# A change to a kernel

A Trainium2 kernel in Tile for eight cores. Each change is traced through the code before it is run; then its result is given, and at the end why.

## The inputs

From the reference program:

~~~python
D_MODEL = 2048
BATCH = 1
SEQ = 256
DEPTH = 1
CTX_LEN = 256
GRID_W = 64
EPS = 1e-6
N_MOD = 6
CONV_DIM = 2048
CONV_WIDTH = 31
DN_HEADS = 16
DN_DK = 128
DN_DV = 128
DN_QK = DN_HEADS * DN_DK
DN_V = DN_HEADS * DN_DV
SHORT_CONV = 5
CHUNK = 64
PEER_HEADS = 8
PEER_KEYS = 128
PEER_EXPERTS = PEER_KEYS * PEER_KEYS
PEER_QDIM = 256
PEER_HALF = PEER_QDIM // 2
PEER_TOPK = 16
PEER_BLOCK = 128
COL_GLU = 2 * CONV_DIM
COL_QKV = 2 * DN_QK + DN_V
COL_Z = DN_V
COL_AB = 4 * DN_HEADS
COL_BR = 2 * D_MODEL
IN_COLS = COL_GLU + COL_QKV + COL_Z + COL_AB + COL_BR
kernel_name = 'hybrid_conv_gdn_peer_prefix_dit'
_drawn_inputs = setup_float32
def setup_float32(seed: int = 0) -> dict:
    key = jax.random.key(0)
    ks = jax.random.split(key, 28)
    f32 = jnp.float32
    D = D_MODEL
    def nrm(k, shape, scale):
        return jax.random.normal(k, shape, f32) * scale
    dt = jnp.exp(jax.random.uniform(ks[14], (DEPTH, 2, DN_HEADS), f32,
                                    float(np.log(1e-3)), float(np.log(1e-1))))
    return {
        'x': nrm(ks[0], (BATCH, SEQ, D), 1.0),
        'c': nrm(ks[1], (BATCH, D), 1.0),
        'ctx': nrm(ks[2], (BATCH, CTX_LEN, D), 1.0),
        'c_ctx': nrm(ks[3], (D,), 1.0),
        'w_mod': nrm(ks[4], (DEPTH, D, N_MOD * D), 0.5 * D ** -0.5),
        'b_mod': nrm(ks[5], (DEPTH, N_MOD * D), 0.02),
        'norm1_g': 1.0 + nrm(ks[6], (DEPTH, D), 0.05),
        'norm2_g': 1.0 + nrm(ks[7], (DEPTH, D), 0.05),
        'w_in': nrm(ks[8], (DEPTH, D, IN_COLS), D ** -0.5),
        'conv_w': nrm(ks[9], (DEPTH, CONV_WIDTH, CONV_DIM), CONV_WIDTH ** -0.5),
        'conv_b': nrm(ks[10], (DEPTH, CONV_DIM), 0.02),
        'conv_ln_g': 1.0 + nrm(ks[11], (DEPTH, CONV_DIM), 0.05),
        'conv_ln_b': nrm(ks[12], (DEPTH, CONV_DIM), 0.02),
        'w_conv_out': nrm(ks[13], (DEPTH, CONV_DIM, D), CONV_DIM ** -0.5),
        'dn_short_w': nrm(ks[15], (DEPTH, SHORT_CONV, COL_QKV), SHORT_CONV ** -0.5),
        'dn_a_log': jnp.log(jax.random.uniform(ks[16], (DEPTH, 2, DN_HEADS), f32, 1.0, 16.0)),
        'dn_dt_bias': dt + jnp.log(-jnp.expm1(-dt)),
        'dn_norm_g': 1.0 + nrm(ks[17], (DEPTH, DN_DV), 0.05),
        'w_dn_out': nrm(ks[18], (DEPTH, DN_V, D), DN_V ** -0.5),
        'w_out': nrm(ks[19], (DEPTH, D, D), D ** -0.5),
        'peer_w_q': nrm(ks[20], (DEPTH, D, PEER_HEADS * PEER_QDIM), D ** -0.5),
        'peer_key1': nrm(ks[21], (DEPTH, PEER_HEADS, PEER_KEYS, PEER_HALF), PEER_HALF ** -0.5),
        'peer_key2': nrm(ks[22], (DEPTH, PEER_HEADS, PEER_KEYS, PEER_HALF), PEER_HALF ** -0.5),
        'peer_u': nrm(ks[23], (DEPTH, PEER_EXPERTS, D), D ** -0.5),
        'peer_v': nrm(ks[24], (DEPTH, PEER_EXPERTS, D), PEER_HEADS ** -0.5),
        'final_g': 1.0 + nrm(ks[25], (D,), 0.05),
    }
def setup_float32(seed=0):
    import zlib
    import numpy as np
    out = dict(_drawn_inputs(seed))
    spreads = {}
    factors = {'ctx': 3.62,
     'c_ctx': 5.771,
     'b_mod': 3.448,
     'norm1_g': 4.549,
     'norm2_g': 15.256,
     'conv_b': 37.259,
     'conv_ln_g': 40.247,
     'conv_ln_b': 64.0,
     'dn_norm_g': 7.417}
    for name, (base, spread) in spreads.items():
        noise = np.random.default_rng([zlib.crc32(name.encode()), seed]).standard_normal(out[name].shape)
        drawn = base * np.exp(spread * noise) if base else spread * noise
        out[name] = jnp.asarray(drawn.astype(out[name].dtype))
    for name, factor in factors.items():
        out[name] = (out[name] * factor).astype(out[name].dtype)
    return out
def setup_inputs():
    return {k: jnp.asarray(v).astype(jnp.bfloat16) for k, v in setup_float32(0).items()}
~~~

## The kernel

This version passes the check below. Parts that the changes do not touch are left out, as marked.

~~~python
import numpy as np
import ml_dtypes
import concourse.bass as bass
from concourse import mybir
from concourse.kernels.custom_comms.mesh import (
    tile_mesh_allgather_device,
    tile_mesh_alltoall_device,
)
BF = mybir.dt.bfloat16
F32 = mybir.dt.float32
U16 = mybir.dt.uint16
U32 = mybir.dt.uint32
F32R = mybir.dt.float32r
AF = mybir.ActivationFunctionType
ALU = mybir.AluOpType
AX = mybir.AxisListType
GROUPS = [list(range(8))]
EPS = 1e-6
KB = 1024
def input_shard_spec():
    return {}
def _const_tables():
# ... lines 23 to 48 left out
def kernel(tc, ins, outs):
# ... lines 50 to 55 left out
    V, S, P, T, G = nc.vector, nc.scalar, nc.tensor, nc.tensor, nc.gpsimd
    SY = nc.sync
    with tc.sbuf_pool(name="R", bufs=1) as RP, tc.sbuf_pool(name="M", bufs=1) as MP, tc.psum_pool(name="PS", bufs=1) as PP:
        def R(shape, dt, off, name):
            return RP.tile(shape, dt, name=name, offset=off)
        def M(shape, dt, name, tag=None, bufs=1):
            return MP.tile(shape, dt, name=name, tag=tag or name, bufs=bufs)
        def ps(name, shape=(128, 512), dt=F32, tag="mm", bufs=3):
            return PP.tile(list(shape), dt, name=name, tag=tag, bufs=bufs)
        def psm(name, shape=(128, 512), dt=F32):
            return ps(name, shape, dt, "mm", 2)
        def psg(name, shape=(128, 512), dt=F32):
            return ps(name, shape, dt, "gd", 4)
        def pst(name, shape=(128, 1024), dt=BF):
            return ps(name, shape, dt, "tr", 2)
        def par(ap, j):
            return ap.rearrange("p (c q) -> p q c", q=2)[:, j, :]
        def after(a, b):
            tc.add_manual_dep(a.ins, b.ins.name, mybir.DependencyInfo(mybir.DependencyClass.Sync, mybir.DependencyReason.DATA),
                              reason="load order")
# ... lines 76 to 83 left out
        S.dma_start(out=cb[:], in_=cb_d[:, 0:424])
        vr1 = M([64, 128], BF, "vr1", tag="vrow", bufs=3)
        S.dma_start(out=vr1[0:16, :], in_=ins["c"][0, :].rearrange("(k p) -> k p", p=128))
        S.dma_start(out=vr1[16:32, :], in_=ins["c_ctx"][:].rearrange("(k p) -> k p", p=128))
        S.dma_start(out=vr1[32:48, :], in_=ins["norm1_g"][0, :].rearrange("(k p) -> k p", p=128))
        S.dma_start(out=vr1[48:64, :], in_=ins["norm2_g"][0, :].rearrange("(k p) -> k p", p=128))
        vr2 = M([96, 128], BF, "vr2", tag="vrow", bufs=3)
        S.dma_start(out=vr2[:], in_=ins["b_mod"][0, :].rearrange("(k p) -> k p", p=128))
# ... lines 92 to 96 left out
        identf, tri0, tri1, ntri0, ntri1, onesf, samef = [cf[:, 128 * i:128 * (i + 1)] for i in range(7)]
# ... lines 98 to 126 left out
        st = {}
# ... lines 128 to 133 left out
        V.memset(mhalf[:], -0.5)
        def rsq(out, in_, scale, eps):
            n = out.shape[-1]
            V.tensor_scalar(out, in_, scale, eps, ALU.mult, ALU.add)
            return G.tensor_tensor(out, out, mhalf[:, 0:n], ALU.pow)
# ... lines 139 to 158 left out
        def h_half(pt, k2, c, a):
            xt = xc if c else xl
            for kk in range(2):
                k = 2 * k2 + kk
                oc = pt[:, kk * 256 + a * 128:kk * 256 + a * 128 + 128]
                for w in range(2):
                    P.matmul(oc, xt[:, a, k * 128:(k + 1) * 128], dgh[:, 2 * c + a, w, :], start=(w == 0), stop=(w == 1))
        def h_mm(k2, c, pool):
            pt = pool("ph")
            for a in range(2):
                h_half(pt, k2, c, a)
            return pt
        PEO = tc.manual_schedule(engines={mybir.EngineType.PE})
# ... lines 172 to 177 left out
        t_ = V.tensor_copy(vec1[:], pv[:, 0:64])
        after(t_, st["sq0"])
        bm = M([128, 96], F32, "bm")
        t_ = V.tensor_copy(bm[:], pv2[:, 0:96])
# ... lines 182 to 229 left out
        def h_ev(k2, c, pt):
            for kk in range(2):
                k = 2 * k2 + kk
                if c:
                    S.activation(hT[c][:, k, :], pt[:, kk * 256:(kk + 1) * 256], AF.Identity,
                                 scale=gn1[:, c, k:k + 1], bias=sh1[:, c, k:k + 1])
                else:
                    V.tensor_scalar(hT[c][:, k, :], pt[:, kk * 256:(kk + 1) * 256], gn1[:, c, k:k + 1],
                                    sh1[:, c, k:k + 1], ALU.mult, ALU.add)
# ... lines 239 to 243 left out
        def proj(out, s, j, c):
            for k in range(16):
                P.matmul(out, wsec[s][:, k, j * 128:(j + 1) * 128], hT[c][:, k, :], start=(k == 0), stop=(k == 15))
        so = [80 * KB]
        def SC(shape, dt, name):
            n = int(np.prod(shape[1:])) * (2 if dt == BF else 4)
            t = R(shape, dt, so[0], name)
            so[0] += (n + 31) // 32 * 32
            assert so[0] <= 112 * KB, so[0]
            return t
# ... lines 254 to 263 left out
        def proj_sec(s):
            for j in range(2):
                pp = psm("pj")
                nseg = 1 if s == "q" else 2
                for c in range(nseg):
                    proj(pp[:, c * 256:(c + 1) * 256], s, j, c)
                ev = pp[:, 0:nseg * 256].rearrange("p (c t) -> p c t", c=nseg)
                if j == 0:
                    V.tensor_copy(pads[s, j][:, :, 2:258], ev)
                else:
                    S.copy(pads[s, j][:, :, 2:258], ev)
        sqt = {}
        def conv_sec(s):
            n = 256 if s == "q" else 512
            si = "qkv".index(s)
            for j in range(2):
# ... lines 280 to 285 left out
                S.activation(th[:, 0:n], pp[:, 0:n], AF.Tanh, scale=0.5)
                V.scalar_tensor_tensor(convT[s][:, j, :], th[:, 0:n], 1.0, pp[:, 0:n], ALU.add, ALU.mult)
                if s == "v":
                    continue
                sqt[s, j] = M([128, 512], BF, "sq", tag="th2", bufs=2)
                S.activation(sqt[s, j][:, 0:n], convT[s][:, j, :], AF.Square)
        def norm_sec(s):
            nt = 2 if s == "q" else 4
            pss = psg("pss", (128, 8))
            for j in range(2):
                for a in range(nt):
                    P.matmul(pss[:, j * nt + a:j * nt + a + 1], sqt[s, j][:, a * 128:(a + 1) * 128], onesb[:, 0:1], start=True, stop=True)
            if s == "k":
                st["rkk"] = rsq(rk[:, 0:8], pss[:, 0:8], 1.0, 4 * EPS)
            else:
                st["rkq"] = rsq(rk[:, 8:12], pss[:, 0:4], 128.0, 512 * EPS)
        cdg = {}
        def cdiag(j):
# ... lines 304 to 307 left out
            for tap in range(31):
                dst = t[0][:, tap, :] if j else t[tap // 16][:, tap % 16, :]
                cdg[j, tap] = dst
                if (j and tap % 4) or (not j and tap % 2):
                    t_ = G.tensor_scalar(dst, ident, cw[:, j, tap:tap + 1], None, ALU.mult)
                    if j:
                        after(t_, st["rkq"])
                else:
                    V.tensor_scalar(dst, ident, cw[:, j, tap:tap + 1], None, ALU.mult)
# ... lines 317 to 329 left out
        for j in range(2):
            P.transpose(pv3[:, 8 + 8 * j:13 + 8 * j], par(vr4[:], j), ident[0:5, 0:5])
        own = M([128, 7], F32, "own")
        V.tensor_copy(own[:], pv3[:, 0:7])
        own2 = M([128, 10], F32, "own2")
        V.tensor_copy(own2[:].rearrange("p (v j) -> p j v", j=2), pv3[:, 8:24].rearrange("p (j v) -> p j v", j=2)[:, :, 0:5])
        for si, s in ((1, "k"), (2, "v"), (0, "q")):
            for j in range(2):
                for tap in range(5):
                    i = si * 2 + j
                    if s == "q":
                        S.activation(sdg[:, i * 5 + tap, :], ident, AF.Copy, scale=sw[:, i, tap:tap + 1])
                    else:
                        V.tensor_scalar(sdg[:, i * 5 + tap, :], ident, sw[:, i, tap:tap + 1], None, ALU.mult)
# ... lines 344 to 356 left out
        avf = av[:].rearrange("p (a d) h -> p a (d h)", a=4)
        V.tensor_tensor(avf, avf, dtb[:].rearrange("p d h -> p (d h)").unsqueeze(1).broadcast_to([128, 4, 4]), ALU.add)
        avx = av[:].rearrange("p a h -> p (a h)")
        sp1 = M([128, 16], F32, "sp1")
        V.scalar_tensor_tensor(sp1[:], avx, -1.0, avx, ALU.mult, ALU.min)
        S.activation(sp1[:], sp1[:], AF.Exp)
        S.activation(alg[:], alg[:], AF.Exp)
        S.activation(bv[:], bv[:], AF.Tanh, scale=0.5)
        S.activation(sp1[:], sp1[:], AF.Ln, bias=1.0)
        V.scalar_tensor_tensor(sp1[:], avx, 0.0, sp1[:], ALU.max, ALU.add)
        gg = M([128, 4, 4], F32, "gg")
        V.scalar_tensor_tensor(gg[:], sp1[:].rearrange("p (a e) -> p a e", a=4), -1.0,
                               alg[:].rearrange("p d h -> p (d h)").unsqueeze(1).broadcast_to([128, 4, 4]), ALU.mult, ALU.mult)
        nbet = M([128, 4, 4], F32, "nbet")
        V.tensor_scalar(nbet[:].rearrange("p a e -> p (a e)"), bv[:].rearrange("p a h -> p (a h)"), -0.5, -0.5, ALU.mult, ALU.add)
        hbet = M([128, 4, 4], F32, "hbet")
        V.tensor_scalar(hbet[:], nbet[:], -0.5, None, ALU.mult)
        rk = M([128, 12], F32, "rk")
        cdiag(0)
        proj_sec("v")
        pgc = psg("pgc", (128, 4, 4, 2))
        for d in range(2):
            P.matmul(pgc[:, :, 2 * d:2 * d + 2, 0], trif[d], gg[:, :, 2 * d:2 * d + 2], start=True, stop=True)
        P.matmul(pgc[:, :, :, 1], onesf, gg[:], start=True, stop=True)
        gc = M([128, 4, 4], F32, "gc")
        gl = M([128, 4, 4], F32, "gl")
# ... lines 383 to 414 left out
        def colw(nm, off, name, tag=None):
            t = R([128, 16, 256], BF, off, name) if off is not None else M([128, 16, 256], BF, name, tag=tag or name)
            SY.dma_start(out=t[:], in_=ins[nm][0, :, :].rearrange("(k p) c -> p k c", p=128)[:, :, bass.ds(pid * 256, 256)])
            return t
# ... lines 419 to 421 left out
        def wm2_load(m):
            st["wm2", m] = R([128, 16, 256], BF, (64 + 8 * (m % 2)) * KB, f"wm2_{m}")
            SY.dma_start(out=st["wm2", m][:], in_=wmod[:, :, bass.ds(pid * 256 + (m + 2) * 2048, 256)])
        ustg_off = {3: 64, 4: 68, 5: 72, 6: 76, 7: 8, 8: 12, 9: 16, 10: 20, 14: 8, 15: 12}
        def u_load(i, gate=None):
            n = uorder.index(i)
            if n in ustg_off:
                ustg[i] = R([128, 2048], BF, ustg_off[n] * KB, f"ustg{i}")
            else:
                ustg[i] = M([128, 2048], BF, "ustg", tag="stg", bufs=3)
            t_ = SY.dma_start(out=ustg[i][:], in_=utab[bass.ds(pid * 2048 + i * 128, 128), :])
            if gate is not None:
                after(t_, gate)
        wm2_load(0)
        wm2_load(1)
# ... lines 437 to 443 left out
        gn2 = M([128, 2], F32, "gn2")
        up = M([128, 2, 4, 94], BF, "up")
        G.memset(up[:], 0.0)
        zs = M([128, 2, 256], F32, "zs", tag="wab")
        brt = M([128, 2, 2, 256], BF, "brt")
        uc = M([128, 2, 256], F32, "uc", tag="dgh")
        def f_mod(m):
            if m % 2 == 0:
                st["pm2"] = psm("pm2", (128, 4))
            pm2 = st["pm2"]
            for j in range(2):
                c = (m % 2) * 2 + j
                for k in range(16):
                    P.matmul(pm2[:, c:c + 1], par(st["wm2", m][:, k, :], j),
                             scv[:, k, 0:1], start=(k == 0), stop=(k == 15))
                    yield 30
            if m < 2:
                wm2_load(m + 2)
            if m % 2:
                h = (m // 2) * 4
                V.scalar_tensor_tensor(mo2[:, h:h + 4], pm2[:], 0.5, own2[:, 2 + h:6 + h], ALU.mult, ALU.add)
            if m == 3:
                V.tensor_scalar(gt1[:], mo2[:, 0:2], 0.25, None, ALU.mult)
                V.scalar_tensor_tensor(gn2[:], mo2[:, 4:6], 1.0, own2[:, 0:2], ALU.add, ALU.mult)
        def f_proj(s, mid=None):
            pp = psm("pj2", (128, 2, 256))
            for j in range(2):
                for k in range(16):
                    if j == 0 and k == 8 and mid is not None:
                        mid()
                    P.matmul(pp[:, j, :], wsec[s][:, k, j * 128:(j + 1) * 128], hT[0][:, k, :], start=(k == 0), stop=(k == 15))
                    yield 125
            st["pp"] = pp
        def f_u(i):
            uT[i] = R([128, 8, 128, 2], BF, 48 * KB + 4 * KB * ((i + 4) % 16), f"uT{i}")
            up_ = ustg[i][:].bitcast(F32R)
            for hf in range(2):
                pt = (psg if st.get("late") else pst)("ptu", (128, 4, 128), F32)
                for k in range(4):
                    P.transpose(pt[:, k, :].bitcast(F32R), up_[:, (hf * 4 + k) * 128:(hf * 4 + k + 1) * 128], identf.bitcast(F32R))
                    yield 100
                dst = uT[i][:, hf * 4:(hf + 1) * 4, :, :].rearrange("p c e q -> p (c e q)")
                src = pt[:].rearrange("p c e -> p (c e)").bitcast(BF)
                if hf == 0 or i % 3 == 2:
                    t_ = V.tensor_copy(dst, src)
                    if "gate" in st:
                        after(t_, st["gate"])
                else:
                    S.copy(dst, src)
        def f_conv(j):
            pc_ = psm("pcv", (128, 4, 64))
            for tap in range(31):
                P.matmul(pc_[:], cdg[j, tap], up[:, j, :, tap:tap + 64], start=(tap == 0), stop=(tap == 30))
                yield 125
            S.activation(uc[:, j, :], pc_[:].rearrange("p r w -> p (r w)"), AF.Identity, bias=own[:, j:j + 1])
        uorder = [4, 5, 6, 7, 8, 9, 10, 11, 12, 13, 14, 15, 0, 1, 2, 3]
        def ln_stats(lsg):
            ls = M([128, 4], F32, "ls")
            V.tensor_reduce(ls[:], lsg[:].rearrange("p r f -> p f r"), AX.X, ALU.add)
            V.tensor_scalar(ls[:], ls[:], 1.0 / 2048, None, ALU.mult)
            lv = M([128, 4], F32, "lv")
            V.tensor_tensor(lv[:, 0:2], ls[:, 0:2], ls[:, 0:2], ALU.mult)
            V.tensor_tensor(lv[:, 0:2], ls[:, 2:4], lv[:, 0:2], ALU.subtract)
            V.tensor_scalar(lv[:, 0:2], lv[:, 0:2], 0.0, None, ALU.max)
            rsq(lv[:, 0:2], lv[:, 0:2], 1.0, EPS)
            V.scalar_tensor_tensor(lv[:, 2:4], ls[:, 0:2], -1.0, lv[:, 0:2], ALU.mult, ALU.mult)
            dgl = M([128, 4, 128], F32, "dgl", tag="th", bufs=2)
            st["lvp"] = V.tensor_tensor(dgl[:], identf.unsqueeze(1).broadcast_to([128, 4, 128]), lv[:].unsqueeze(2).broadcast_to([128, 4, 128]), ALU.mult)
            return dgl
        def u_step(n):
            while uorder[n] not in ustg:
                yield 10 ** 9
            yield from f_u(uorder[n])
            if n < 3:
                u_load(uorder[n + 11])
            elif n in (7, 8):
                u_load(uorder[n + 7])
            if n in (3, 5, 7, 9):
                st["d5"] = d5 = M([128, 4, 128], BF, "d5", tag="un", bufs=3)
                mv = st["m5g"][:].rearrange("p r f -> p (r f)")[:, (n - 3) * 2:(n - 3) * 2 + 4]
                G.tensor_tensor(d5[:], ident.unsqueeze(1).broadcast_to([128, 4, 128]), mv.unsqueeze(2).broadcast_to([128, 4, 128]), ALU.mult)
            if n in (4, 6, 8, 10):
                p5 = psm("p5")
                for kk in range(4):
                    P.matmul(p5[:, kk * 128:(kk + 1) * 128], onesb, st["d5"][:, kk, :], start=True, stop=True)
                    yield 66
                S.copy(st["m5B"][:, (n - 4) * 256:(n - 2) * 256].rearrange("p (r c q) -> p r q c", r=2, q=2), p5[:].rearrange("p (r q c) -> p r q c", r=2, q=2))
        def filler():
            yield from f_mod(0)
            yield from f_mod(1)
            yield from f_proj("a")
            ga_ = M([128, 2, 256], F32, "aev", tag="th2", bufs=2)
            S.copy(ga_[:], st["pp"][:])
            wco = st["wco"] = colw("w_conv_out", 24 * KB, "wco")
            yield from f_proj("g")
            st["wdn"] = colw("w_dn_out", 32 * KB, "wdn")
            gth = M([128, 2, 256], F32, "gth", tag="th2", bufs=2)
            S.activation(gth[:], st["pp"][:], AF.Tanh, scale=0.5)
            for j in range(2):
                V.scalar_tensor_tensor(up[:, j, :, 15:79], gth[:, j, :].rearrange("p (r w) -> p r w", r=4), 1.0,
                                       ga_[:, j, :].rearrange("p (r w) -> p r w", r=4), ALU.add, ALU.mult)
            yield from f_mod(2)
            yield from f_mod(3)
            mo5 = M([128, 2], F32, "mo5")
            V.tensor_copy(mo5[:], mo2[:, 6:8])
            m5g = st["m5g"] = M([128, 8, 2], F32, "m5g")
            tile_mesh_allgather_device(tc, m5g[:], mo5[:], "R p f -> S p R f", replica_groups=GROUPS)
            for n in range(3, 7):
                u_load(uorder[n])
            yield from f_conv(0)
            yield from f_conv(1)
            for n in (0, 1, 2, 9, 10):
                u_load(uorder[n])
            usq = M([128, 2, 256], F32, "usq", tag="th2", bufs=2)
            S.activation(usq[:], uc[:], AF.Square)
            pxo = psm("pxo", (128, 2, 2, 128), BF)
            for j in range(2):
                for a in range(2):
                    P.transpose(pxo[:, j, a, :], par(xo[:, a, :], j), ident)
                    yield 66
            xT = st["xT"] = M([128, 2, 256], BF, "xT", tag="up")
            S.copy(xT[:].rearrange("p j t -> p (j t)"), pxo[:].rearrange("p j a t -> p (j a t)"))
            pls = psm("pls", (128, 4))
            for w, src in ((0, uc), (1, usq)):
                for a in range(2):
                    for j in range(2):
                        P.matmul(pls[:, 2 * w + a:2 * w + a + 1], src[:, j, a * 128:(a + 1) * 128], onesf[:, 0:1], start=(j == 0), stop=(j == 1))
                        yield 120
            lst = M([128, 4], F32, "lst")
            V.tensor_copy(lst[:], pls[:])
            lsg = M([128, 8, 4], F32, "lsg")
            tile_mesh_allgather_device(tc, lsg[:], lst[:], "R p f -> S p R f", replica_groups=GROUPS)
            yield from f_proj("z", lambda: st.__setitem__("lv", ln_stats(lsg)))
            lv = st["lv"]
            zth = M([128, 2, 256], F32, "zth", tag="th2", bufs=2)
            S.activation(zth[:], st["pp"][:], AF.Tanh, scale=0.5)
            t_ = V.scalar_tensor_tensor(zs[:], zth[:], 1.0, st["pp"][:], ALU.add, ALU.mult)
            after(t_, st["lvp"])
            pbc = psm("pbc", (128, 4, 128))
            for i in range(4):
                P.matmul(pbc[:, i, :], onesf, lv[:, i, :], start=True, stop=True)
                yield 263
            hg = M([128, 4], F32, "hg")
            V.tensor_scalar(hg[:], own[:, 2:6], 0.5, None, ALU.mult)
            us = M([128, 2, 256], BF, "us", tag="ags", bufs=2)
            rB = pbc[:, 0:2, :].rearrange("p a t -> p (a t)")
            mB = pbc[:, 2:4, :].rearrange("p a t -> p (a t)")
            for j in range(2):
                un = M([128, 256], F32, "un", tag="un", bufs=3)
                V.tensor_tensor(un[:], uc[:, j, :], rB, ALU.mult)
                V.tensor_tensor(un[:], un[:], mB, ALU.add)
                uth = M([128, 256], F32, "uth", tag="un", bufs=3)
                S.activation(uth[:], un[:], AF.Tanh, scale=hg[:, j:j + 1], bias=hg[:, 2 + j:3 + j])
                V.tensor_scalar(un[:], un[:], own[:, 2 + j:3 + j], own[:, 4 + j:5 + j], ALU.mult, ALU.add)
                V.scalar_tensor_tensor(us[:, j, :], uth[:], 1.0, un[:], ALU.add, ALU.mult)
            usG = M([128, 8, 512], BF, "usG", tag="Cc")
            tile_mesh_allgather_device(tc, usG[:], us[:].rearrange("p j t -> p (j t)"), "R p f -> S p R f", replica_groups=GROUPS)
            st["usG"] = True
            yield from f_proj("b1")
            S.activation(brt[:, 0, :, :], st["pp"][:], AF.Tanh, scale=0.5)
            while not st.get("late"):
                yield 10 ** 9
            yield from u_step(0)
            yield from f_proj("b2")
            S.activation(brt[:, 1, :, :], st["pp"][:], AF.Tanh, scale=0.5)
            st["m5B"] = M([128, 2048], BF, "m5B")
            yield from u_step(1)
            yield from u_step(2)
            pyc = psm("pyc", (128, 2, 256))
            for j in range(2):
                for k in range(16):
                    P.matmul(pyc[:, j, :], wco[:, k, j * 128:(j + 1) * 128], usG[:, k // 2, (k % 2) * 256:(k % 2) * 256 + 256],
                             start=(k == 0), stop=(k == 15))
                    yield 125
            m1 = st["m1"] = M([128, 2, 256], F32, "m1", tag="th2", bufs=2)
            V.scalar_tensor_tensor(m1[:], brt[:, 0, :, :], 1.0, pyc[:], ALU.add, ALU.mult)
            for n in range(3, 16):
                yield from u_step(n)
        fgen = filler()
        def fill(ns):
            while ns > 0:
                try:
                    ns -= next(fgen)
                except StopIteration:
                    return
        def fill_until(key):
            while key not in st:
                next(fgen)
        def tok(s, dst, nt):
            pt = pst("ptk", (128, 2, nt, 128))
            for j in range(2):
                for a in range(nt):
                    P.transpose(pt[:, j, a, :], convT[s][:, j, a * 128:(a + 1) * 128], ident)
            if s == "v":
                S.copy(dst[:], pt[:])
                return
            c0 = 0 if s == "k" else 8
            V.tensor_tensor(dst[:].rearrange("p j a t -> p (j a) t"), pt[:].rearrange("p j a t -> p (j a) t"),
                            rk[:, c0:c0 + 2 * nt].unsqueeze(2).broadcast_to([128, 2 * nt, 128]), ALU.mult)
        def feat(src, dst, nt):
            pt = pst("ptk2", (128, 2, nt, 128))
            for j in range(2):
                for a in range(nt):
                    P.transpose(pt[:, j, a, :], src[:, j, a, :], ident)
            V.tensor_copy(dst[:], pt[:])
        conv_sec("v")
        tok("k", kn, 4)
        conv_sec("q")
        feat(kn, knT, 4)
        fill(700)
        go = [0]
        def GT(shape, dt, name):
            n = int(np.prod(shape[1:])) * (2 if dt == BF else 4)
            t = R(shape, dt, go[0], name)
            go[0] += n
            assert go[0] <= 16 * KB
            return t
        gs = [80 * KB]
        def GS(n, name):
            t = R([128, n], BF, gs[0], name)
            gs[0] += 2 * n
            assert gs[0] <= gs_end
            return t
        gring = {}
        def GR(n, name, bufs):
            base, cnt = gring.get(name, (None, 0))
            if base is None:
                base = gs[0]
                gs[0] += 2 * n * bufs
                assert gs[0] <= gs_end
            gring[name] = (base, cnt + 1)
            return R([128, n], BF, base + (cnt % bufs) * 2 * n, f"{name}_{cnt}")
# ... lines 676 to 689 left out
        def qgscale():
            for h in range(2):
                for a in range(2):
                    for d in range(2):
                        V.tensor_scalar(qg[:, h, a, d, :], qn[:, h, a, :], eg[:, a, 2 * d + h:2 * d + h + 1], None, ALU.mult)
        def p8(t, seg):
            return t[:, 4 * seg:4 * seg + 4, :]
        for seg in (1, 0):
            pg = psg("pgram", (128, 2, 2, 128))
            for h in range(2):
                for a in range(2):
                    kt_ = knT[:, h, 2 * seg + a, :]
                    P.matmul(pg[:, h, a, :], kt_, kt_, start=True, stop=True)
            ees = {}
            for d in range(2):
                pr = psg("pr", (128, 4, 128))
                P.matmul(pr[:], ident, negm[d].unsqueeze(1).broadcast_to([128, 4, 128]), start=True, stop=False)
                for h in range(2):
                    for a in range(2):
# ... lines 709 to 719 left out
            if seg == 1:
                norm_sec("q")
                cdiag(1)
                fill(1000)
                tok("v", vn, 4)
                fill(500)
                tok("q", qn, 2)
                fill(500)
                feat(qn, qnT, 2)
                qgscale()
            else:
                fill(1500)
                pq = psg("pqk", (128, 2, 2, 128))
                for h in range(2):
                    for a in range(2):
                        P.matmul(pq[:, h, a, :], qnT[:, h, a, :], knT[:, h, a, :], start=True, stop=True)
                S.copy(qk[:], pq[:])
                for d in range(2):
# ... lines 738 to 745 left out
        def attn():
            pa = pst("pat", (128, 2, 4, 128))
            for d in range(2):
                for p in range(4):
                    P.transpose(pa[:, d, p, :], ees[d][:, p, :], ident)
            S.copy(at[:], pa[:])
        def qgs():
            pa = pst("pqg", (128, 8, 128))
            for i in range(8):
                h, a, d = i // 4, i // 2 % 2, i % 2
                P.transpose(pa[:, i, :], qg[:, h, a, d, :], ident)
            S.copy(qgT[:].rearrange("p h a d t -> p (h a d) t"), pa[:])
        mkv = mk[:].rearrange("p (l w c) -> p l w c", l=7, w=2)
        for lvl in range(7):
            sz = 1 << lvl
            def half(ap, w):
                return ap.rearrange("p q (n two s) -> p q n two s", two=2, s=sz)[:, :, :, w, :]
            def half1(ap, w):
                return ap.rearrange("p (n two s) -> p n two s", two=2, s=sz)[:, :, w, :]
            def comp(ap):
                return ap.rearrange("p q (n s) -> p q n s", s=sz)
            def mask(w):
                m = half1(mkv[:, lvl, w, :], w)
                return m.unsqueeze(1).broadcast_to([128, 8, 64 // sz, sz])
            if lvl == 0:
                for d in range(2):
# ... lines 772 to 775 left out
                    V.copy_predicated(half(DM[d][:], d), mask(d), half(MM[d][:], d))
                fill(1500)
                continue
            for d in range(2):
                py = psg("py", (128, 8, 64))
                for p in range(8):
                    P.matmul(py[:, p, :], MM[d][:, p, :], half1(DT[d][:, p, :], 1 - d), start=True, stop=True)
                S.copy(half(yys[d], 1 - d), comp(py[:]))
                if d == 0:
                    fill(300)
            if lvl == 2:
                attn()
            elif lvl == 3:
                qgs()
            else:
                fill(500)
            for d in range(2):
                pzt = psg("pzt", (128, 8, 64))
                for p in range(8):
                    P.matmul(pzt[:, p, :], DM[d][:, p, :], half1(yys[d][:, p, :], 1 - d), start=True, stop=True)
                if lvl < 6:
                    pz = psg("pz", (128, 8, 64))
                    for p in range(8):
                        P.matmul(pz[:, p, :], yys[d][:, p, :], half1(DM[d][:, p, :], d), start=True, stop=True)
                if lvl == 6:
                    r0, c0 = 64 * d, 64 - 64 * d
                    S.copy(DT[d][r0:r0 + 64, 0:4, c0:c0 + 64], pzt[r0:r0 + 64, 0:4, :])
                    V.tensor_copy(DT[d][r0:r0 + 64, 4:8, c0:c0 + 64], pzt[r0:r0 + 64, 4:8, :])
                    continue
                if lvl == 5:
                    for n in range(2):
                        r0, c0 = 64 * n + 32 * d, 64 * n + 32 - 32 * d
                        (V.tensor_copy if n else S.copy)(DT[d][r0:r0 + 32, :, c0:c0 + 32], pzt[r0:r0 + 32, :, 32 * n:32 * n + 32])
                    for n in range(2):
                        r0, c0 = 64 * n + 32 - 32 * d, 64 * n + 32 * d
                        (V.tensor_copy if n else S.copy)(DM[d][r0:r0 + 32, :, c0:c0 + 32], pz[r0:r0 + 32, :, 32 * n:32 * n + 32])
                    continue
                V.copy_predicated(half(DT[d][:], 1 - d), mask(1 - d), comp(pzt[:]))
                if lvl < 6:
                    V.copy_predicated(half(DM[d][:], d), mask(d), comp(pz[:]))
            fill(500)
        Sst = {}
        RF = 380
        vnew = {}
        chains = [(h, d) for d in range(2) for h in range(2)]
        for step in range(4):
            pk, pvn, psn, vds = {}, {}, {}, {}
            if step:
                for d in range(2):
                    pk[d] = psg("pks", (128, 2, 128))
                    for h in range(2):
                        P.matmul(pk[d][:, h, :], knT[:, h, order[d][step], :], Sst[h, d, step - 1][:], start=True, stop=True)
                    fill(RF)
            for d in range(2):
                tl = order[d][step]
                pvn[d] = psg("pvn", (128, 2, 128))
                for h in range(2):
                    e = 2 * d + h
                    if step:
                        X = GR(128, "xx", 4)
                        V.scalar_tensor_tensor(X[:], pk[d][:, h, :], neg[:, tl, e:e + 1], vb[:, e, tl, :], ALU.mult, ALU.add)
                        X = X[:]
                    else:
                        X = vb[:, e, tl, :]
                    P.matmul(pvn[d][:, h, :], DT[d][:, 4 * (tl // 2) + 2 * h + tl % 2, :], X, start=True, stop=True)
                fill(RF)
            for d in range(2):
                tl = order[d][step]
                if step < 3:
                    psn[d] = psg("psn", (128, 2, 128))
                    for h in range(2):
                        e = 2 * d + h
                        vd = GR(128, "vd", 4)
                        S.activation(vd[:], pvn[d][:, h, :], AF.Copy, scale=ekd[:, tl, e:e + 1])
                        P.matmul(psn[d][:, h, :], kn[:, h, tl, :], vd[:], start=True, stop=True)
                    fill(RF)
                if step >= 2:
                    vw = GS(256, f"vw{step}{d}")
# ... lines 854 to 856 left out
            if step < 3:
                for d in range(2):
                    tl = order[d][step]
                    for h in range(2):
                        e = 2 * d + h
                        Sn = GS(128, f"S{h}{d}{step}")
                        if step:
                            V.scalar_tensor_tensor(Sn[:], Sst[h, d, step - 1][:], egl[:, tl, e:e + 1], psn[d][:, h, :], ALU.mult, ALU.add)
                        else:
                            V.tensor_copy(Sn[:], psn[d][:, h, :])
                        Sst[h, d, step] = Sn
        po = psg("po", (128, 4, 128))
        for h in range(2):
            for a in range(2):
                st0 = 2 + a
                st1 = 3 - a
                o_ = po[:, 2 * h + a, :]
                P.matmul(o_, qgT[:, h, a, 0, :], Sst[h, 0, st0 - 1][:], start=True, stop=False)
                P.matmul(o_, qgT[:, h, a, 1, :], Sst[h, 1, st1 - 1][:], start=False, stop=False)
                P.matmul(o_, at[:, 0, 2 * h + a, :], vnew[h, 0, a], start=False, stop=False)
                P.matmul(o_, at[:, 1, 2 * h + a, :], vnew[h, 1, a], start=False, stop=True)
        sso = M([128, 4], F32, "sso")
        osq = M([128, 128], BF, "osq")
        for i in range(4):
            S.activation(osq[:], po[:, i, :], AF.Square, accum_out=sso[:, i:i + 1])
        ro = M([128, 4], F32, "ro")
        t_ = V.tensor_scalar(ro[:], sso[:], 1.0 / 128, EPS, ALU.mult, ALU.add)
        if "lvp" in st:
            after(t_, st["lvp"])
        G.tensor_tensor(ro[:], ro[:], mhalf[:, 0:4], ALU.pow)
        on = M([128, 4, 128], BF, "on", tag="ee", bufs=2)
        for i in range(4):
            V.tensor_scalar(on[:, i, :], po[:, i, :], ro[:, i:i + 1], None, ALU.mult)
        fill(2500)
        pot = psg("pot", (128, 4, 128), BF)
        for i in range(4):
            P.transpose(pot[:, i, :], on[:, i, :], ident)
        og = M([128, 2, 256], BF, "og", tag="ags", bufs=2)
        V.scalar_tensor_tensor(og[:].rearrange("p h t -> p (h t)"), pot[:].rearrange("p h t -> p (h t)"), own[:, 6:7],
                               zs[:].rearrange("p h t -> p (h t)"), ALU.mult, ALU.mult)
        oG = R([128, 8, 512], BF, 0, "oG")
        tile_mesh_allgather_device(tc, oG[:], og[:].rearrange("p j t -> p (j t)"), "R p f -> S p R f", replica_groups=GROUPS)
        st["late"] = True
        fill_until("usG")
        fill(3000)
        wdn, wo = st["wdn"], st["wo"]
        pyd = psm("pyd", (128, 2, 256))
        for j in range(2):
            for k in range(16):
                mm = P.matmul(pyd[:, j, :], wdn[:, k, j * 128:(j + 1) * 128], oG[:, k // 2, (k % 2) * 256:(k % 2) * 256 + 256],
                         start=(k == 0), stop=(k == 15))
                if j + k == 0:
                    for n in (7, 8):
                        u_load(uorder[n], mm)
        fill_until("m1")
        m1, xT = st["m1"], st["xT"]
        m2 = M([128, 2, 256], F32, "m2", tag="th2", bufs=2)
        mg = M([128, 2, 256], BF, "mg", tag="ags", bufs=2)
        for j in range(2):
            V.scalar_tensor_tensor(m2[:, j, :], brt[:, 1, j, :], 1.0, pyd[:, j, :], ALU.add, ALU.mult)
            V.tensor_tensor(mg[:, j, :], m1[:, j, :], m2[:, j, :], ALU.add)
        mG = M([128, 8, 512], BF, "mG", tag="Cc")
        tile_mesh_allgather_device(tc, mG[:], mg[:].rearrange("p j t -> p (j t)"), "R p f -> S p R f", replica_groups=GROUPS)
        fill(5500)
        pyo = psm("pyo", (128, 2, 256))
        for j in range(2):
            for k in range(16):
                mm = P.matmul(pyo[:, j, :], par(wo[:, k, :], j), mG[:, k // 2, (k % 2) * 256:(k % 2) * 256 + 256],
                         start=(k == 0), stop=(k == 15))
        xn = M([128, 2, 256], F32, "xn")
        xsq = M([128, 2, 256], F32, "xsq", tag="th2", bufs=2)
        for j in range(2):
            V.scalar_tensor_tensor(xn[:, j, :], pyo[:, j, :], gt1[:, j:j + 1], xT[:, j, :], ALU.mult, ALU.add)
            V.tensor_tensor(xsq[:, j, :], xn[:, j, :], xn[:, j, :], ALU.mult)
        fill(900)
        pxs = psm("pxs", (128, 2))
        for a in range(2):
            for j in range(2):
                P.matmul(pxs[:, a:a + 1], xsq[:, j, a * 128:(a + 1) * 128], onesf[:, 0:1], start=(j == 0), stop=(j == 1))
        xst = M([128, 2], F32, "xst")
        V.tensor_copy(xst[:], pxs[:])
        xsg = M([128, 8, 2], F32, "xsg")
        tile_mesh_allgather_device(tc, xsg[:], xst[:], "R p f -> S p R f", replica_groups=GROUPS)
        xss = M([128, 2], F32, "xss")
        fill(1700)
        V.tensor_reduce(xss[:], xsg[:].rearrange("p r f -> p f r"), AX.X, ALU.add)
        st["gate"] = V.tensor_scalar(xss[:], xss[:], 1.0 / 2048, EPS, ALU.mult, ALU.add)
        G.tensor_tensor(xss[:], xss[:], mhalf[:, 0:2], ALU.pow)
        fill(2600)
        prb = psm("prb", (128, 2, 128))
        for i in range(2):
            dgf = M([128, 128], F32, "dgf", tag="dgf", bufs=2)
            V.tensor_scalar(dgf[:], identf, xss[:, i:i + 1], None, ALU.mult)
            P.matmul(prb[:, i, :], onesf, dgf[:], start=True, stop=True)
        h2o = M([128, 2, 256], BF, "h2o", tag="ags", bufs=2)
        for j in range(2):
# ... lines 953 to 955 left out
        h2 = M([128, 8, 512], BF, "h2", tag="A1")
        tile_mesh_allgather_device(tc, h2[:], h2o[:].rearrange("p j t -> p (j t)"), "R p f -> S p R f", replica_groups=GROUPS)
        fill(10 ** 8)
        pwm = pst("pwm", (128, 512), F32)
        for n in range(8):
            P.matmul(pwm[:], ident, wo[:, 2 * n:2 * n + 2, :], start=True, stop=True)
        def h2k(k):
            return h2[:, k // 2, (k % 2) * 256:(k % 2) * 256 + 256]
# ... lines 964 to 972 left out
        for a in range(2):
            tile_mesh_alltoall_device(tc, xr[:, a, :], xtk[:, a, :], "R (S a) f -> S (R a) f", replica_groups=GROUPS)
        vv = [None] * 16
        vld = [None] * 16
        vtab = ins["peer_v"][0, :, :]
        def load_v(i):
            vv[i] = R([128, 2048], BF, 4 * KB * i, f"v{i}")
            vld[i] = SY.dma_start(out=vv[i][:], in_=vtab[bass.ds(pid * 2048 + i * 128, 128), :])
            after(vld[i], vld[i - 3] if i >= 3 else vgate)
        pk12 = psm("pk12", (128, 2, 128), BF)
        for i in range(2):
            P.transpose(pk12[:, i, :], k12[:, i, :], ident)
        kf = M([128, 2, 128], F32, "kf", tag="brt")
        V.tensor_copy(kf[:], pk12[:])
        pq_ = psm("pq_", (128, 2, 256))
        for j in range(2):
            for k in range(16):
# ... lines 990 to 995 left out
        qf = M([128, 2, 2, 128], F32, "qf", tag="th", bufs=2)
        psc = psm("psc", (128, 2, 2, 128))
        for a in range(2):
            asl = slice(a * 128, (a + 1) * 128)
            V.tensor_copy(qf[:, 0, a, :], pq_[:, 0, asl])
            vgate = S.copy(qf[:, 1, a, :], pq_[:, 1, asl])
            for i in range(2):
                P.matmul(psc[:, a, i, :], qf[:, i, a, :], kf[:, i, :], start=True, stop=True)
        for i in range(12):
            load_v(i)
# ... lines 1006 to 1011 left out
        for a in range(2):
# ... lines 1013 to 1020 left out
            V.tensor_tensor(cand[:, a, :].rearrange("p (x y) -> p x y", x=16), tv[:, a, 0, :].unsqueeze(2).broadcast_to([128, 16, 16]),
                            tv[:, a, 1, :].unsqueeze(1).broadcast_to([128, 16, 16]), ALU.add)
            V.max(best[:, a, 0:8], cand[:, a, :])
            V.max_index(bpos[:, a, 0:8], best[:, a, 0:8], cand[:, a, :])
# ... lines 1025 to 1036 left out
        for i in range(2):
            for a in range(2):
# ... lines 1039 to 1041 left out
                V.tensor_tensor(eq[:], eq[:], tif[:, a, i, :].unsqueeze(1).broadcast_to([128, 16, 16]), ALU.mult)
                V.tensor_reduce(pkd[:, i, a, :], eq[:], AX.X, ALU.add)
        V.tensor_copy(pk[:, 0:2, :, :], pkd[:])
        nb0 = M([128, 2], F32, "nb0")
# ... lines 1046 to 1053 left out
        gl_ = M([128, 16, 256], BF, "gel", tag="Cc")
        def act_tiles(i2, mid=()):
            pac = psg("pac", (128, 2, 256))
            for ii in range(2):
                for k in range(16):
                    P.matmul(pac[:, ii, :], uT[2 * i2 + ii][:, k // 2, :, k % 2], h2k(k), start=(k == 0), stop=(k == 15))
                if ii == 0:
                    for s in mid:
                        s()
            S.activation(gl_[:, 2 * i2:2 * i2 + 2, :], pac[:], AF.Gelu_apprx_tanh)
# ... lines 1064 to 1069 left out
        pkG = M([128, 8, 96], BF, "pkG", tag="swr")
        tile_mesh_allgather_device(tc, pkG[:], pk[:].rearrange("p a b c -> p (a b c)"), "R p f -> S p R f", replica_groups=GROUPS)
        ppk = psm("ppk", (128, 3, 2, 128), BF)
        pkC = M([128, 6, 8, 16], BF, "pkC", tag="up")
        V.tensor_copy(pkC[:].rearrange("p q r k -> p r q k"), pkG[:].rearrange("p r (q k) -> p r q k", q=6))
# ... lines 1075 to 1094 left out
        def scatter(q):
            Ah, Bh = hot[q // 4]
            pw = pst("pw", (128, 4, 128), F32)
            for t in range(4):
                P.matmul(pw[:, t, :], Bh[:, :, q % 4 * 4 + t], Ah[:, :, q % 4 * 4 + t], start=True, stop=True)
            dst = wsnd[:].rearrange("p d (i t) -> p t (d i) ", t=32)[:, q * 4:q * 4 + 4, :]
            if q % 2:
                S.copy(dst, pw[:])
            else:
                V.tensor_copy(dst, pw[:])
# ... lines 1105 to 1127 left out
        def y_part(a, fc, parts=1):
            w = 512 // parts
            for q in range(parts):
                c0 = fc * 512 + q * w
                py_ = psm("pyx")
                for i in range(16):
                    P.matmul(py_[:, 0:w], gl_[:, i, a * 128:(a + 1) * 128], vv[i][:, c0:c0 + w], start=(i == 0), stop=(i == 15))
                V.tensor_tensor(yp[:, a, c0:c0 + w], py_[:, 0:w], m5B[:, c0:c0 + w], ALU.mult)
        def y_send(a, lo, hi):
            cs = slice(lo * 512, hi * 512)
            tile_mesh_alltoall_device(tc, rc[:, a, cs], yp[:, a, cs], "R (S a) f -> S (R a) f", replica_groups=GROUPS)
        def y_sum(a, lo, hi):
            if lo == 0:
                pfs[a] = psg("pf", (128, 256))
                P.matmul(pfs[a][:], ident, xr[:, a, :], start=True, stop=False)
            pf = pfs[a]
            for fc in range(2 * lo, 2 * hi):
                P.matmul(pf[:], sel[:, fc, :], rc[:, a, fc * 256:(fc + 1) * 256], start=False, stop=(fc == 7))
            if hi == 4:
                x2q = R([128, 256], BF, (96 + a) * KB, f"x2q{a}")
                fss = M([128, 1], F32, f"fss{a}")
                S.activation(x2q[:], pf[:], AF.Square, accum_out=fss[:])
                pfs[a] = (pf, fss)
        def y_out(a):
            pf, fss = pfs[a]
            pn = psg("pn", (128, 1))
            P.matmul(pn[:], samef, fss[:], start=True, stop=True)
            rf = M([128, 1], F32, f"rf{a}")
            rsq(rf[:], pn[:], 1.0 / 2048, EPS)
            ob = R([128, 256], BF, (98 + a) * KB, f"ob{a}")
            V.scalar_tensor_tensor(ob[:], pf[:], rf[:], fgB[:], ALU.mult, ALU.mult)
            obG = R([128, 8, 256], BF, (100 + 4 * a) * KB, f"obG{a}")
            tile_mesh_allgather_device(tc, obG[:], ob[:], "R p f -> S p R f", replica_groups=GROUPS)
            for fc in range(8):
                (SY if fc % 2 else S).dma_start(out=ov[a, fc], in_=obG[fc * 16:fc * 16 + 16, :, :])
# ... lines 1163 to 1180 left out
~~~

## The check

Each version is built for the chip and then run in the instruction-level simulator with its race detector on. The run must end, and the outputs must be finite and agree with the reference within bounds. A version can fail by a data race, a semaphore race, a deadlock, NaN or inf, wrong values, a read of memory that it has not written, or a refusal by the build. The simulator fills memory that was never written with NaN and refuses most reads of bytes that still belong to an earlier tile. Tile gives a tile its slot at its first write; tiles of one tag take their slots in the order in which the code first writes them, while other ready work may be reordered; a deadlock over slots is found when the kernel is built.

## Change 1, to the kernel above

~~~diff
--- before.py
+++ after.py
@@ -465,14 +465,23 @@
             if m == 3:
                 V.tensor_scalar(gt1[:], mo2[:, 0:2], 0.25, None, ALU.mult)
                 V.scalar_tensor_tensor(gn2[:], mo2[:, 4:6], 1.0, own2[:, 0:2], ALU.add, ALU.mult)
-        def f_proj(s, mid=None):
-            pp = psm("pj2", (128, 2, 256))
+        PAIR, LS0 = 1, 10
+        def f_proj(s, mid=None, inter=None, first=0):
+            pp = (psg if st.get("late") else psm)("pj2", (128, 2, 256))
             for j in range(2):
                 for k in range(16):
                     if j == 0 and k == 8 and mid is not None:
                         mid()
                     P.matmul(pp[:, j, :], wsec[s][:, k, j * 128:(j + 1) * 128], hT[0][:, k, :], start=(k == 0), stop=(k == 15))
                     yield 125
+                    if inter is not None and j * 16 + k >= first:
+                        gi = st.setdefault("gi", inter[0]())
+                        for _ in range(PAIR):
+                            if next(gi, None) is None:
+                                inter[1]()
+                                inter = None
+                                break
+                            yield 120
             st["pp"] = pp
         def f_u(i):
             uT[i] = R([128, 8, 128, 2], BF, 48 * KB + 4 * KB * ((i + 4) % 16), f"uT{i}")
@@ -499,7 +508,8 @@
         uorder = [4, 5, 6, 7, 8, 9, 10, 11, 12, 13, 14, 15, 0, 1, 2, 3]
         def ln_stats(lsg):
             ls = M([128, 4], F32, "ls")
-            V.tensor_reduce(ls[:], lsg[:].rearrange("p r f -> p f r"), AX.X, ALU.add)
+            t_ = V.tensor_reduce(ls[:], lsg[:].rearrange("p r f -> p f r"), AX.X, ALU.add)
+            after(t_, st["og"])
             V.tensor_scalar(ls[:], ls[:], 1.0 / 2048, None, ALU.mult)
             lv = M([128, 4], F32, "lv")
             V.tensor_tensor(lv[:, 0:2], ls[:, 0:2], ls[:, 0:2], ALU.mult)
@@ -564,21 +574,29 @@
             xT = st["xT"] = M([128, 2, 256], BF, "xT", tag="up")
             S.copy(xT[:].rearrange("p j t -> p (j t)"), pxo[:].rearrange("p j a t -> p (j a t)"))
             pls = psm("pls", (128, 4))
-            for w, src in ((0, uc), (1, usq)):
-                for a in range(2):
-                    for j in range(2):
-                        P.matmul(pls[:, 2 * w + a:2 * w + a + 1], src[:, j, a * 128:(a + 1) * 128], onesf[:, 0:1], start=(j == 0), stop=(j == 1))
-                        yield 120
-            lst = M([128, 4], F32, "lst")
-            V.tensor_copy(lst[:], pls[:])
+            def f_ls():
+                n = 0
+                for w, src in ((0, uc), (1, usq)):
+                    for a in range(2):
+                        for j in range(2):
+                            P.matmul(pls[:, 2 * w + a:2 * w + a + 1], src[:, j, a * 128:(a + 1) * 128], onesf[:, 0:1], start=(j == 0), stop=(j == 1))
+                            n += 1
+                            yield 120
             lsg = M([128, 8, 4], F32, "lsg")
-            tile_mesh_allgather_device(tc, lsg[:], lst[:], "R p f -> S p R f", replica_groups=GROUPS)
-            yield from f_proj("z", lambda: st.__setitem__("lv", ln_stats(lsg)))
-            lv = st["lv"]
+            def s_ls():
+                lst = M([128, 4], F32, "lst")
+                V.tensor_copy(lst[:], pls[:])
+                tile_mesh_allgather_device(tc, lsg[:], lst[:], "R p f -> S p R f", replica_groups=GROUPS)
+            yield from f_proj("z", inter=(f_ls, s_ls), first=LS0)
             zth = M([128, 2, 256], F32, "zth", tag="th2", bufs=2)
             S.activation(zth[:], st["pp"][:], AF.Tanh, scale=0.5)
             t_ = V.scalar_tensor_tensor(zs[:], zth[:], 1.0, st["pp"][:], ALU.add, ALU.mult)
-            after(t_, st["lvp"])
+            st["zs"] = True
+            while "og" not in st:
+                yield 10 ** 9
+            yield from f_proj("b1", lambda: st.__setitem__("lv", ln_stats(lsg)))
+            S.activation(brt[:, 0, :, :], st["pp"][:], AF.Tanh, scale=0.5)
+            lv = st["lv"]
             pbc = psm("pbc", (128, 4, 128))
             for i in range(4):
                 P.matmul(pbc[:, i, :], onesf, lv[:, i, :], start=True, stop=True)
@@ -599,17 +617,10 @@
             usG = M([128, 8, 512], BF, "usG", tag="Cc")
             tile_mesh_allgather_device(tc, usG[:], us[:].rearrange("p j t -> p (j t)"), "R p f -> S p R f", replica_groups=GROUPS)
             st["usG"] = True
-            yield from f_proj("b1")
-            S.activation(brt[:, 0, :, :], st["pp"][:], AF.Tanh, scale=0.5)
-            while not st.get("late"):
-                yield 10 ** 9
-            yield from u_step(0)
             yield from f_proj("b2")
             S.activation(brt[:, 1, :, :], st["pp"][:], AF.Tanh, scale=0.5)
             st["m5B"] = M([128, 2048], BF, "m5B")
-            yield from u_step(1)
-            yield from u_step(2)
-            pyc = psm("pyc", (128, 2, 256))
+            pyc = psg("pyc", (128, 2, 256))
             for j in range(2):
                 for k in range(16):
                     P.matmul(pyc[:, j, :], wco[:, k, j * 128:(j + 1) * 128], usG[:, k // 2, (k % 2) * 256:(k % 2) * 256 + 256],
@@ -617,7 +628,7 @@
                     yield 125
             m1 = st["m1"] = M([128, 2, 256], F32, "m1", tag="th2", bufs=2)
             V.scalar_tensor_tensor(m1[:], brt[:, 0, :, :], 1.0, pyc[:], ALU.add, ALU.mult)
-            for n in range(3, 16):
+            for n in range(16):
                 yield from u_step(n)
         fgen = filler()
         def fill(ns):
@@ -815,7 +826,7 @@
                     V.copy_predicated(half(DM[d][:], d), mask(d), comp(pz[:]))
             fill(500)
         Sst = {}
-        RF = 380
+        RF = 250
         vnew = {}
         chains = [(h, d) for d in range(2) for h in range(2)]
         for step in range(4):
@@ -888,19 +899,20 @@
         for i in range(4):
             V.tensor_scalar(on[:, i, :], po[:, i, :], ro[:, i:i + 1], None, ALU.mult)
         fill(2500)
+        fill_until("zs")
         pot = psg("pot", (128, 4, 128), BF)
         for i in range(4):
             P.transpose(pot[:, i, :], on[:, i, :], ident)
         og = M([128, 2, 256], BF, "og", tag="ags", bufs=2)
-        V.scalar_tensor_tensor(og[:].rearrange("p h t -> p (h t)"), pot[:].rearrange("p h t -> p (h t)"), own[:, 6:7],
+        st["og"] = V.scalar_tensor_tensor(og[:].rearrange("p h t -> p (h t)"), pot[:].rearrange("p h t -> p (h t)"), own[:, 6:7],
                                zs[:].rearrange("p h t -> p (h t)"), ALU.mult, ALU.mult)
         oG = R([128, 8, 512], BF, 0, "oG")
         tile_mesh_allgather_device(tc, oG[:], og[:].rearrange("p j t -> p (j t)"), "R p f -> S p R f", replica_groups=GROUPS)
         st["late"] = True
         fill_until("usG")
-        fill(3000)
+        fill(700)
         wdn, wo = st["wdn"], st["wo"]
-        pyd = psm("pyd", (128, 2, 256))
+        pyd = psg("pyd", (128, 2, 256))
         for j in range(2):
             for k in range(16):
                 mm = P.matmul(pyd[:, j, :], wdn[:, k, j * 128:(j + 1) * 128], oG[:, k // 2, (k % 2) * 256:(k % 2) * 256 + 256],
~~~

### Trace

1. Diff in order.
 - `f_proj`: new `inter`, `first`; `pj2` moves from tag "mm" (2 banks) to "gd" (4 banks) once "late" is set.
 - `ln_stats`: its reduce gets `after(t_, st["og"])`.
 - Filler: the `pls` matmuls become the generator `f_ls`, run inside the z projection; `lst` copy and `lsg` gather become `s_ls`.
 - Filler: `after(zs, lvp)` goes; new key "zs"; a pause until "og"; b1 moves before `pbc` and carries `ln_stats`.
 - Filler: `while not late` goes; `u_step(0..2)` move behind `m1`; `pyc` moves to "gd".
 - Main: `RF` 380 to 250; `fill_until("zs")`; `st["og"]`; `fill(3000)` to `fill(700)`; `pyd` moves to "gd".

2. Does the interleaving issue all of `pls`? `f_ls` yields 2·2·2 = 8 times. With `first=10` and `PAIR = 1`, j·16+k = 10 (j=0, k=10) makes the first `next`, value 120. Index 14 issues the fifth matmul (w=1, a=0, j=0). Index 17 issues the eighth. Index 18 returns None, runs `s_ls`, sets `inter = None` and breaks. `st.setdefault("gi", inter[0]())` builds an unused generator on later trips, but the stored one is kept. The last index, 31, skips the block. All eight are written before `V.tensor_copy(lst[:], pls[:])`.

3. Can the two accumulation groups spoil each other? The Trainium skill says that `first_mm` clears written-bits over its whole bank, on the quadrants that the matmul writes. `pls` and `pj2` are two tiles, each padded to its own bank, so the start of a `pls` column clears nothing of `pj2`. Inside `pls` each column runs start then stop before the next column begins. Nothing adds to a cleared partial sum.

4. Are there "mm" banks for both? Before z the tag held `pcv` and `pxo`, freed by the `uc` activation and the `xT` copy on ScalarE. `pj2` is written first (index 0), `pls` second (index 10), both before "late". The printed main code between `fill(700)` and `pyd` takes only "gd" and "tr" tiles. `pls` is freed by `lst`, `pj2` by the `zth` and `zs` reads. `pbc` then has a bank. Two needed, two present.

5. Does a cycle arise between `og` and `ln_stats`? `after(t_, st["og"])` puts the reduce behind `og`. `og` needs `zs`, `pot`, `own`. `zs` formerly waited for `lvp`, which would close a cycle, but that line is deleted. The other wait is `if "lvp" in st: after(t_, st["lvp"])` on `ro`. "lvp" is set only by `ln_stats`, called in b1 at k=8, and b1 is behind `while "og" not in st`; `ro` is emitted before `st["og"]` exists. The condition is false there. The edges run z, `zs`, `og`, reduce, `lv`, `pbc`: no cycle.

6. Can the Python generator spin? `fill_until("zs")` stops once "zs" is set; the step that sets it runs on to `yield 10 ** 9` and returns. Had the filler reached the pause earlier, every `fill` returns after one such yield, and "zs" is already present. No `fill` lies between `st["og"] =` and `st["late"] = True`. `fill_until("usG")` then runs b1, with "late" true, hence "gd". `lv` is read from `st` after b1 ends, long after `mid()` at k=8. A smaller `RF` only leaves more work to `fill_until("zs")`.

7. Is "gd" (4 banks) enough? `po` is released by the `on` scalings and `pot` by `og`. b1's `pj2` is released by `S.activation(brt[:, 0...])`. Then b2's `pj2` opens, and after `fill(700)` roughly six of its matmuls have been issued. `pyd` opens in the middle, `pyc` after b2, and the first `ptu` with the step that sets "m1". The most live are `pj2`, `pyd`, `pyc`, `ptu`: four. `pj2` is read by `brt[:, 1]`, which waits for nothing later on TensorE; `pyc` is freed by `m1`, and `pyd` by `m2`, which needs b2, already issued. No matmul waits for a reader behind itself in the PE order.

8. Do the later "mm" tiles lock? `p5` now falls among `pyo`, `pxs`, `prb`. At most one `p5` is unfinished at a pause, and the main tile before it is read by VectorE without further matmuls: `pyo` by `xn`, `pxs` by `xst`. `ptu` copies behind `st["gate"]` wait on the `xsg` gather, whose `pxs` matmuls were issued earlier. The order is acyclic.

9. Tags in SBUF. "ags": `og`, `us`, `mg`, `h2o` are now written in that order; `mg` takes the slot of `og`, released by the `oG` gather. "th2": `usq` is read to index 17 of z, `zth` follows, then `m1`, `m2`; `m1` reuses bytes whose readers have been issued. "un": `d5` comes after the last `uth` and waits for its readers. "Cc": `usG` is read by `pyc` before `mG` is written, since `fill_until("m1")` precedes `mg`. No tile grows.

10. Does b1 lose its weights or `hT[0]`? Between `og` and b1 is only `oG`, at R bytes 0 to 8 KB. The `GT` tiles lie at 0 to 16 KB and are allocated just after `fill(700)`, while the filler is still in its early `f_mod` work, so b1's weights cannot stand there without already having been overwritten in the previous order. `hT[0]` was read by b2 after "late" before too, so it outlives `oG`. The early `ustg` loads in the filler keep their place ahead of z, and in both versions b1 follows them.

11. Do the moved `u_step`s find their data? Loads for n = 0, 1, 2 and 3 to 6 precede z. n = 7, 8 are loaded at the first `pyd` matmul, before step 7. Steps 0 to 2 load entries 11 to 13 into "stg", whose three slots are released by those same steps' transposes. On the SP queue they come after loads 7 and 8; load 7 waits for a `pyd` matmul ahead of every `u_step` in PE order. `m5B` is created before `pyc`, and its first write is in step 4. `m5g` is gathered before the convolutions. `uT` for n = 0 goes to 80 KB, over the `yys` tiles, read before `pot`; for n = 8 to 48 KB, after b2. `fill(10 ** 8)` empties the generator before `act_tiles`.

12. Are the new operands legal? `pyc` and `pyd` are [128, 2, 256] fp32, one 2 KiB bank. `m1` and `zs` each take one PSUM tensor input, within the Trainium skill's limit of one for VectorE. GpSimd receives no PSUM operand.

13. Weighing: no fault remains. The riskiest new access is the `ln_stats` reduce tied behind `og`; the removed `after(t_, st["lvp"])` on `zs`, and the false `"lvp" in st` test, keep it acyclic. Next is `pls` sharing the two "mm" banks with z, closed by the early release of `pcv` and `pxo`. The forecast is that the version runs to the end with matching values; the remaining doubt is the unprinted placement of the weights.

Verdict before the run: it passes the check (chance of passing: 83 in 100).

### Result

The version passed the check.

## Why change 1 passed

A near version read memory that it had not written, or went out of bounds:

~~~text
concourse.bass_interp.WorkerFailure: Worker process crashed during simulation: 4 (exit code 1), 5 (exit code 1), 6 (exit code 1), 7 (exit code 1), 8 (exit code 1)
Worker 4 raised RuntimeError: Attempt to read data for sbuf tensor zs_934 (id: 102) accessed memory that's potentially conflicting with
- wab_135 (line 62, id: 19)
(The other workers' errors are in this exception's `raised`, and on stderr.)
~~~

From that version to this one (the hunks that bear on the fault; 5 others are left out):

~~~diff
--- before.py
+++ after.py
@@ -565,19 +575,27 @@
             S.copy(xT[:].rearrange("p j t -> p (j t)"), pxo[:].rearrange("p j a t -> p (j a t)"))
             pls = psm("pls", (128, 4))
-            for w, src in ((0, uc), (1, usq)):
-                for a in range(2):
-                    for j in range(2):
-                        P.matmul(pls[:, 2 * w + a:2 * w + a + 1], src[:, j, a * 128:(a + 1) * 128], onesf[:, 0:1], start=(j == 0), stop=(j == 1))
-                        yield 120
-            lst = M([128, 4], F32, "lst")
-            V.tensor_copy(lst[:], pls[:])
+            def f_ls():
+                n = 0
+                for w, src in ((0, uc), (1, usq)):
+                    for a in range(2):
+                        for j in range(2):
+                            P.matmul(pls[:, 2 * w + a:2 * w + a + 1], src[:, j, a * 128:(a + 1) * 128], onesf[:, 0:1], start=(j == 0), stop=(j == 1))
+                            n += 1
+                            yield 120
             lsg = M([128, 8, 4], F32, "lsg")
-            tile_mesh_allgather_device(tc, lsg[:], lst[:], "R p f -> S p R f", replica_groups=GROUPS)
-            yield from f_proj("z", lambda: st.__setitem__("lv", ln_stats(lsg)))
-            lv = st["lv"]
+            def s_ls():
+                lst = M([128, 4], F32, "lst")
+                V.tensor_copy(lst[:], pls[:])
+                tile_mesh_allgather_device(tc, lsg[:], lst[:], "R p f -> S p R f", replica_groups=GROUPS)
+            yield from f_proj("z", inter=(f_ls, s_ls), first=LS0)
             zth = M([128, 2, 256], F32, "zth", tag="th2", bufs=2)
             S.activation(zth[:], st["pp"][:], AF.Tanh, scale=0.5)
             t_ = V.scalar_tensor_tensor(zs[:], zth[:], 1.0, st["pp"][:], ALU.add, ALU.mult)
-            after(t_, st["lvp"])
+            st["zs"] = True
+            while "og" not in st:
+                yield 10 ** 9
+            yield from f_proj("b1", lambda: st.__setitem__("lv", ln_stats(lsg)))
+            S.activation(brt[:, 0, :, :], st["pp"][:], AF.Tanh, scale=0.5)
+            lv = st["lv"]
             pbc = psm("pbc", (128, 4, 128))
             for i in range(4):
@@ -886,9 +900,10 @@
             V.tensor_scalar(on[:, i, :], po[:, i, :], ro[:, i:i + 1], None, ALU.mult)
         fill(2500)
+        fill_until("zs")
         pot = psg("pot", (128, 4, 128), BF)
         for i in range(4):
             P.transpose(pot[:, i, :], on[:, i, :], ident)
         og = M([128, 2, 256], BF, "og", tag="ags", bufs=2)
-        V.scalar_tensor_tensor(og[:].rearrange("p h t -> p (h t)"), pot[:].rearrange("p h t -> p (h t)"), own[:, 6:7],
+        st["og"] = V.scalar_tensor_tensor(og[:].rearrange("p h t -> p (h t)"), pot[:].rearrange("p h t -> p (h t)"), own[:, 6:7],
                                zs[:].rearrange("p h t -> p (h t)"), ALU.mult, ALU.mult)
         oG = R([128, 8, 512], BF, 0, "oG")
~~~

The risk is trace order: the filler writes `zs` and the main code reads it in `og`. Each `fill(...)` advances the generator by a budget, so nothing in `fill(2500)` ensures that the write has been emitted. The change cuts `RF` from 380 to 250. Its fills occur 20 times in the chain steps (4, 6, 6, 4), so the budget falls from 7600 to 5000.

The near version's `RF` is not printed, since five hunks are left out; the printed ones show that it went from `fill(2500)` straight to `pot` and `og`. `zs` uses `tag="wab"`, and a tile gets its slot at its first write. With the write not yet emitted, the read met bytes of the earlier tile. The message names this pair: reading `zs_934` conflicts with `wab_135`.

Here `st["zs"] = True` stands directly after the instruction that writes `zs`, and `fill_until("zs")` runs the generator until then. The rule comes from the check's text on slots and the message. No cycle follows: `after(t_, st["lvp"])` on that write is gone, and `ln_stats`, which sets "lvp", is called only past `while "og" not in st`.

On a chip. No chip run of this version is shown, and a pass in the simulator leaves that open.

The trace in hindsight. The forecast was right, but the deciding place was only brushed. Step 6 shows that `fill_until("zs")` ends and that a smaller `RF` leaves it more work; it does not say that without it `og` reads `zs` before any write. Step 13 therefore names the `ln_stats` reduce as riskiest, while the near run broke at the `zs` read. Step 5 rightly rules out the cycle.

Step 7, "roughly six of its matmuls": seven. The `next` that sets "usG" already issues the first b2 matmul, and `fill(700)` makes six more calls at 125 each. Its four-bank count stands.

Step 10 rests on left-out lines for where the b1 weights lie; the pass settles that doubt for the simulator.

To carry over. When a budgeted generator emits a tile's writer and other code emits its reader, check that a key set after the write, or a fill that empties the generator, not a smaller fill amount, guarantees the write is emitted first, especially when budgets are cut and the tile's tag has an earlier owner.
